# SBUF row length and start offset of the normalised-activation tiles and the weight-ring tiles

A Trainium2 kernel in Tile, reviewed for correctness before it was run.

## The reference

~~~python
import numpy as np
import jax, jax.numpy as jnp
from jax import lax
D_MODEL = 1024
BATCH = 1
SEQ = 512
DEPTH = 1
POOL_WINDOWS = (2, 4, 8, 16)
N_POOL_GROUPS = len(POOL_WINDOWS)
POOL_GROUP = D_MODEL // 8
POOL_WIDTH = POOL_GROUP * N_POOL_GROUPS
HEAD_DIM = 64
N_HEADS = D_MODEL // HEAD_DIM
N_KV_GROUPS = 2
HEADS_PER_GROUP = N_HEADS // N_KV_GROUPS
ATTN_WIDTH = N_HEADS * HEAD_DIM
N_NSA_BRANCHES = 3
KV_WIDTH = N_NSA_BRANCHES * 2 * N_KV_GROUPS * HEAD_DIM
CMP_BLOCK = 32
CMP_STRIDE = 16
CMP_HIDDEN = 128
SLC_BLOCK = 64
SLC_TOP_N = 8
WINDOW = 512
Q_BLOCK = 32
ROPE_THETA = 10000.0
SCALE = HEAD_DIM ** -0.5
FORCE_BONUS = 1000.0
NEG_INF = -1e30
N_MERGE = 2
OFF_Q = POOL_WIDTH
OFF_KV = OFF_Q + ATTN_WIDTH
OFF_NSA_G = OFF_KV + KV_WIDTH
OFF_MERGE_G = OFF_NSA_G + N_NSA_BRANCHES * N_HEADS
IN_WIDTH = OFF_MERGE_G + N_MERGE * D_MODEL
D_FF = 2752
CONV_WIDTH = 3
EPS = 1e-6
kernel_name = "hybrid_pool_nsa_convffn"
def rms_norm(x, w):
    xf = x.astype(jnp.float32)
    y = xf * lax.rsqrt(jnp.mean(xf * xf, axis=-1, keepdims=True) + EPS)
    return (y * w.astype(jnp.float32)).astype(x.dtype)
def rope(x, pos):
    half = HEAD_DIM // 2
    freqs = ROPE_THETA ** (-jnp.arange(half, dtype=jnp.float32) / half)
    ang = pos.astype(jnp.float32)[:, None] * freqs[None, :]
    shp = (1, pos.shape[0]) + (1,) * (x.ndim - 3) + (half,)
    cos = jnp.cos(ang).reshape(shp)
    sin = jnp.sin(ang).reshape(shp)
    xf = x.astype(jnp.float32)
    x1, x2 = xf[..., :half], xf[..., half:]
    return jnp.concatenate([x1 * cos - x2 * sin, x2 * cos + x1 * sin], axis=-1).astype(x.dtype)
def masked_softmax(s, mask):
    s = jnp.where(mask, s.astype(jnp.float32), NEG_INF)
    p = jax.nn.softmax(s, axis=-1)
    return jnp.where(mask, p, 0.0)
def pool_mixer(u, pool_w, pool_scale):
    B, S, _ = u.shape
    ug = u.reshape(B, S, N_POOL_GROUPS, POOL_GROUP).astype(jnp.float32)
    c = jnp.pad(jnp.cumsum(ug, axis=1), ((0, 0), (1, 0), (0, 0), (0, 0)))
    t = jnp.arange(S)
    outs = []
    for gi, w in enumerate(POOL_WINDOWS):
        lo = jnp.maximum(t + 1 - w, 0)
        cnt = jnp.minimum(t + 1, w).astype(jnp.float32)
        outs.append((c[:, 1:, gi] - c[:, lo, gi]) / cnt[None, :, None])
    pooled = jnp.stack(outs, axis=2) - ug
    y = jnp.einsum('bsgc,gcd->bsgd', pooled.astype(u.dtype), pool_w)
    return y.reshape(B, S, POOL_WIDTH) * pool_scale
def compress(k, pos_emb, w1, b1, w2):
    B, S = k.shape[0], k.shape[1]
    n_cmp = (S - CMP_BLOCK) // CMP_STRIDE + 1
    idx = np.arange(n_cmp)[:, None] * CMP_STRIDE + np.arange(CMP_BLOCK)[None, :]
    blk = k[:, idx] + pos_emb[None, None, :, None, :]
    flat = jnp.moveaxis(blk, 3, 2).reshape(B, n_cmp, N_KV_GROUPS, CMP_BLOCK * HEAD_DIM)
    hid = jax.nn.gelu(flat @ w1 + b1)
    return hid @ w2
def nsa_attention(q, k, v, nsa_g, cmp_pos, cmp_w1, cmp_b1, cmp_w2):
    B, S = q.shape[0], q.shape[1]
    k_c, k_s, k_w = k[:, :, 0], k[:, :, 1], k[:, :, 2]
    v_c, v_s, v_w = v[:, :, 0], v[:, :, 1], v[:, :, 2]
    k_cmp = compress(k_c, cmp_pos[0], cmp_w1[0], cmp_b1[0], cmp_w2[0])
    v_cmp = compress(v_c, cmp_pos[1], cmp_w1[1], cmp_b1[1], cmp_w2[1])
    n_cmp = k_cmp.shape[1]
    cmp_end = jnp.asarray(np.arange(n_cmp) * CMP_STRIDE + CMP_BLOCK - 1, dtype=jnp.int32)
    n_slc = S // SLC_BLOCK
    n_sel = min(SLC_TOP_N, n_slc)
    ci = np.arange(n_cmp)[:, None]
    sj = np.arange(n_slc)[None, :]
    overlap = jnp.asarray(((ci * CMP_STRIDE < (sj + 1) * SLC_BLOCK) &
                           (ci * CMP_STRIDE + CMP_BLOCK > sj * SLC_BLOCK)).astype(np.float32))
    ks_blk = k_s.reshape(B, n_slc, SLC_BLOCK, N_KV_GROUPS, HEAD_DIM).transpose(0, 3, 1, 2, 4)
    vs_blk = v_s.reshape(B, n_slc, SLC_BLOCK, N_KV_GROUPS, HEAD_DIM).transpose(0, 3, 1, 2, 4)
    pad = ((0, 0), (WINDOW, 0), (0, 0), (0, 0))
    kw_pad = jnp.pad(k_w, pad)
    vw_pad = jnp.pad(v_w, pad)
    b_ix = jnp.arange(B)[:, None, None, None]
    g_ix = jnp.arange(N_KV_GROUPS)[None, :, None, None]
    blk_ids = jnp.arange(n_slc)
    def chunk(args):
        qc, gc, start = args
        tq = start + jnp.arange(Q_BLOCK)
        qg = qc.reshape(B, Q_BLOCK, N_KV_GROUPS, HEADS_PER_GROUP, HEAD_DIM)
        s_c = jnp.einsum('bqghd,bngd->bghqn', qg, k_cmp)
        p_c = masked_softmax(s_c, cmp_end[None, :] <= tq[:, None])
        o_c = jnp.einsum('bghqn,bngd->bqghd', p_c.astype(v_cmp.dtype), v_cmp)
        imp = jnp.einsum('bghqn,nj->bgqj', p_c, overlap)
        cur = tq // SLC_BLOCK
        forced = ((blk_ids[None] == 0) | (blk_ids[None] == cur[:, None]) |
                  (blk_ids[None] == cur[:, None] - 1)).astype(jnp.float32)
        valid_b = blk_ids[None] * SLC_BLOCK <= tq[:, None]
        score = jnp.where(valid_b, imp + FORCE_BONUS * forced, NEG_INF)
        _, idx = lax.top_k(score, n_sel)
        kg = ks_blk[b_ix, g_ix, idx]
        vg = vs_blk[b_ix, g_ix, idx]
        m_tok = n_sel * SLC_BLOCK
        kpos = idx[..., None] * SLC_BLOCK + jnp.arange(SLC_BLOCK)
        mask_s = (kpos <= tq[None, None, :, None, None]).reshape(B, N_KV_GROUPS, 1, Q_BLOCK, m_tok)
        s_s = jnp.einsum('bqghd,bgqnld->bghqnl', qg, kg).reshape(B, N_KV_GROUPS, HEADS_PER_GROUP, Q_BLOCK, m_tok)
        p_s = masked_softmax(s_s, mask_s)
        o_s = jnp.einsum('bghqm,bgqmd->bqghd', p_s.astype(vg.dtype),
                         vg.reshape(B, N_KV_GROUPS, Q_BLOCK, m_tok, HEAD_DIM))
        kw = lax.dynamic_slice_in_dim(kw_pad, start, Q_BLOCK + WINDOW, axis=1)
        vw = lax.dynamic_slice_in_dim(vw_pad, start, Q_BLOCK + WINDOW, axis=1)
        kp = start - WINDOW + jnp.arange(Q_BLOCK + WINDOW)
        dist = tq[:, None] - kp[None, :]
        mask_w = (dist >= 0) & (dist < WINDOW) & (kp[None, :] >= 0)
        s_w = jnp.einsum('bqghd,bkgd->bghqk', qg, kw)
        p_w = masked_softmax(s_w, mask_w)
        o_w = jnp.einsum('bghqk,bkgd->bqghd', p_w.astype(vw.dtype), vw)
        gc = gc.reshape(B, Q_BLOCK, N_KV_GROUPS, HEADS_PER_GROUP, N_NSA_BRANCHES)
        o = gc[..., 0:1] * o_c + gc[..., 1:2] * o_s + gc[..., 2:3] * o_w
        return o.reshape(B, Q_BLOCK, ATTN_WIDTH)
    n_q = S // Q_BLOCK
    q_chunks = q.reshape(B, n_q, Q_BLOCK, N_HEADS, HEAD_DIM).transpose(1, 0, 2, 3, 4)
    g_chunks = nsa_g.reshape(B, n_q, Q_BLOCK, N_HEADS, N_NSA_BRANCHES).transpose(1, 0, 2, 3, 4)
    starts = jnp.arange(n_q, dtype=jnp.int32) * Q_BLOCK
    out = lax.map(chunk, (q_chunks, g_chunks, starts))
    return out.transpose(1, 0, 2, 3).reshape(B, S, ATTN_WIDTH)
def token_mixer(h, w_in, pool_w, pool_scale, q_norm_w, k_norm_w, cmp_pos, cmp_w1, cmp_b1,
                cmp_w2, w_pool_br, w_attn_br, w_o):
    B, S, _ = h.shape
    z = h @ w_in
    u_pool = z[..., :OFF_Q]
    q = z[..., OFF_Q:OFF_KV].reshape(B, S, N_HEADS, HEAD_DIM)
    kv = z[..., OFF_KV:OFF_NSA_G].reshape(B, S, N_NSA_BRANCHES, 2, N_KV_GROUPS, HEAD_DIM)
    nsa_g = jax.nn.sigmoid(z[..., OFF_NSA_G:OFF_MERGE_G].astype(jnp.float32)).astype(h.dtype)
    nsa_g = nsa_g.reshape(B, S, N_HEADS, N_NSA_BRANCHES)
    merge_g = jax.nn.sigmoid(z[..., OFF_MERGE_G:].astype(jnp.float32)).astype(h.dtype)
    merge_g = merge_g.reshape(B, S, N_MERGE, D_MODEL)
    pos = jnp.arange(S)
    q = rope(rms_norm(q, q_norm_w), pos) * SCALE
    k = rope(rms_norm(kv[:, :, :, 0], k_norm_w[:, None, :]), pos)
    v = kv[:, :, :, 1]
    y_pool = pool_mixer(u_pool, pool_w, pool_scale) @ w_pool_br
    y_attn = nsa_attention(q, k, v, nsa_g, cmp_pos, cmp_w1, cmp_b1, cmp_w2) @ w_attn_br
    merged = merge_g[:, :, 0] * y_pool + merge_g[:, :, 1] * y_attn
    return merged @ w_o
def conv_ffn(h, w_up, conv_w, conv_b, w_down):
    S = h.shape[1]
    u = h @ w_up
    up = jnp.pad(u, ((0, 0), (CONV_WIDTH - 1, 0), (0, 0)))
    c = conv_b + conv_w[0] * up[:, 0:S]
    for tap in range(1, CONV_WIDTH):
        c = c + conv_w[tap] * up[:, tap:tap + S]
    gate, val = jnp.split(c, 2, axis=-1)
    return (jax.nn.silu(gate) * val) @ w_down
def setup_inputs(seed: int = 0) -> dict:
    key = jax.random.key(seed)
    ks = jax.random.split(key, 20)
    f32 = jnp.float32
    nrm = lambda k, shape, s: jax.random.normal(k, shape, f32) * s
    L = DEPTH
    return {
        "x": jax.random.normal(ks[0], (BATCH, SEQ, D_MODEL), f32),
        "attn_norm_w": 1.0 + nrm(ks[1], (L, D_MODEL), 0.05),
        "w_in": nrm(ks[2], (L, D_MODEL, IN_WIDTH), D_MODEL ** -0.5),
        "pool_w": nrm(ks[3], (L, N_POOL_GROUPS, POOL_GROUP, POOL_GROUP), POOL_GROUP ** -0.5),
        "pool_scale": 1.0 + nrm(ks[4], (L, POOL_WIDTH), 0.1),
        "q_norm_w": 1.0 + nrm(ks[5], (L, HEAD_DIM), 0.05),
        "k_norm_w": 1.0 + nrm(ks[6], (L, N_NSA_BRANCHES, HEAD_DIM), 0.05),
        "cmp_pos": nrm(ks[7], (L, 2, CMP_BLOCK, HEAD_DIM), 0.5),
        "cmp_w1": nrm(ks[8], (L, 2, CMP_BLOCK * HEAD_DIM, CMP_HIDDEN), (CMP_BLOCK * HEAD_DIM) ** -0.5),
        "cmp_b1": nrm(ks[9], (L, 2, CMP_HIDDEN), 0.02),
        "cmp_w2": nrm(ks[10], (L, 2, CMP_HIDDEN, HEAD_DIM), CMP_HIDDEN ** -0.5),
        "w_pool_br": nrm(ks[11], (L, POOL_WIDTH, D_MODEL), POOL_WIDTH ** -0.5),
        "w_attn_br": nrm(ks[12], (L, ATTN_WIDTH, D_MODEL), ATTN_WIDTH ** -0.5),
        "w_o": nrm(ks[13], (L, D_MODEL, D_MODEL), D_MODEL ** -0.5),
        "ffn_norm_w": 1.0 + nrm(ks[14], (L, D_MODEL), 0.05),
        "w_up": nrm(ks[15], (L, D_MODEL, 2 * D_FF), D_MODEL ** -0.5),
        "conv_w": nrm(ks[16], (L, CONV_WIDTH, 2 * D_FF), CONV_WIDTH ** -0.5),
        "conv_b": nrm(ks[17], (L, 2 * D_FF), 0.02),
        "w_down": nrm(ks[18], (L, D_FF, D_MODEL), D_FF ** -0.5),
    }
def reference(x, attn_norm_w, w_in, pool_w, pool_scale, q_norm_w, k_norm_w, cmp_pos, cmp_w1,
              cmp_b1, cmp_w2, w_pool_br, w_attn_br, w_o, ffn_norm_w, w_up, conv_w, conv_b, w_down):
    for l in range(DEPTH):
        h = rms_norm(x, attn_norm_w[l])
        x = x + token_mixer(h, w_in[l], pool_w[l], pool_scale[l], q_norm_w[l], k_norm_w[l],
                            cmp_pos[l], cmp_w1[l], cmp_b1[l], cmp_w2[l], w_pool_br[l],
                            w_attn_br[l], w_o[l])
        h = rms_norm(x, ffn_norm_w[l])
        x = x + conv_ffn(h, w_up[l], conv_w[l], conv_b[l], w_down[l])
    return x
_drawn_inputs = setup_inputs
def setup_inputs(seed=0):
    import zlib
    import numpy as np
    out = dict(_drawn_inputs(seed))
    spreads = {}
    factors = {'q_norm_w': 8.0, 'k_norm_w': 8.0, 'cmp_b1': 8.0, 'conv_b': 4.252}
    for name, (base, spread) in spreads.items():
        noise = np.random.default_rng([zlib.crc32(name.encode()), seed]).standard_normal(out[name].shape)
        drawn = base * np.exp(spread * noise) if base else spread * noise
        out[name] = __import__('jax').numpy.asarray(drawn.astype(out[name].dtype))
    for name, factor in factors.items():
        out[name] = (out[name] * factor).astype(out[name].dtype)
    return out
~~~

## The kernel before

This version passed the check below.

~~~python
import math
from contextlib import ExitStack
import ml_dtypes
import numpy as np
import concourse.bass as bass
import concourse.tile as tile
from concourse import mybir
from concourse._compat import with_exitstack
F32 = mybir.dt.float32
F32R = mybir.dt.float32r
BF16 = mybir.dt.bfloat16
AF = mybir.ActivationFunctionType
ALU = mybir.AluOpType
AX = mybir.AxisListType
PSUM = bass.MemoryType.PSUM
P = 128
S = 512
D = 1024
NB = S // P
KC = D // P
DH = 64
NH = 16
DFF = 2752
NFT = 43
NG = 22
EPS = 1e-6
NEG = -1e30
_PAR = [
    ("ident", 128), ("fn", 8), ("psc", 4), ("conv", NFT * 4), ("b1", 2), ("vrow", 1),
    ("cos", 128), ("sin", 128), ("nw", 256), ("pos", 32), ("icnt", 64),
]
_OFF = {}
_o = 0
for _n, _w in _PAR:
    _OFF[_n] = (_o, _w)
    _o += _w
NPAR = _o
NKEEP = _OFF["cos"][0]
PBASE = [0, 128, 384, 768]
TBASE = [0, 512, 1024, 896]
TGROUPS = ((0,), (1, 3), (2,))
NCAUS = 1280
PBB = 3
DEPTH = 1
NF1 = 8
NPRE = 2
SB = 3
SHORT = 0
PW = 1
RW = "tile"
ORD = 0
SQE = (0, 1, 0, 1, 0, 0, 1, 1)
TW = (0,) * 6
PIW = (1,) * 4
POW = (0,) * 4
HB = 6
KQ = 3
CW = 1
TAIL = 5
KCAST = (1, 0, 0, 0, 0, 0, 0, 0)
WARM = 15
WKN = {0: 1, 1: 3, 2: 2, 4: 2}
START = ((2, 2, 2, 2), (1, 1, 1, 1))
SS = (0, 0, 0, 0)
ST = (1, 1, 1)
@with_exitstack
def layer(ctx: ExitStack, tc: tile.TileContext, par, masks, xT, w_kva, w_tm, w_fm, w_pl, w_pbr,
          w_ab, w_o, w_up, w_dn, w_dl, cw1, cw2, outT):
    nc = tc.nc
    v, a, g, pe = nc.vector, nc.scalar, nc.gpsimd, nc.tensor
    cnt = [0]
    def nm(s):
        cnt[0] += 1
        return f"{s}{cnt[0]}"
    def pool(stack, name, **kw):
        return stack.enter_context(tc.tile_pool(name=name, bufs=1, **kw))
    def r32(ap):
        return ap.bitcast(F32)
    def split(hi, lo, src, scale=None, eng=None, cast=None):
        if scale is None:
            if cast is None:
                a.activation(hi, src, AF.Copy)
            else:
                cast.tensor_copy(hi, src)
            (eng or v).tensor_tensor(lo, src, r32(hi), ALU.subtract)
        else:
            a.activation(hi, src, AF.Copy, scale=scale)
            v.scalar_tensor_tensor(lo, src, scale, r32(hi), ALU.mult, ALU.subtract)
    def mm3(ps, pairs, first=True, last=True):
        n = len(pairs)
        for i, ((sh, sl), (mh_, ml_)) in enumerate(pairs):
            pe.matmul(ps, sh, mh_, start=first and i == 0, stop=False)
            pe.matmul(ps, sh, ml_, start=False, stop=False)
            pe.matmul(ps, sl, mh_, start=False, stop=last and i == n - 1)
    cp = pool(ctx, "cp")
    xp = pool(ctx, "xp")
    ypp = pool(ctx, "ypp")
    wr = pool(ctx, "wr")
    mix = ExitStack()
    qo = pool(mix, "qo")
    kvp = pool(mix, "kvp")
    psg = pool(ctx, "psg", space=PSUM)
    kv = ExitStack()
    pss = pool(kv, "pss", space=PSUM)
    pst = pool(kv, "pst", space=PSUM)
    pso = pool(kv, "pso", space=PSUM)
    preq = ExitStack()
    pp = pool(preq, "pp")
    pre = ExitStack()
    p1 = pool(pre, "p1", side="right")
    def bank(p, tag, name, bufs):
        return p.tile([P, S], F32, tag=tag, name=nm(name), bufs=bufs)
    bank_g = lambda n: bank(psg, "g", n, 2)
    bank_s = lambda n: bank(pss, "s", n, SB)
    bank_t = lambda n: bank(pst, "t", n, 5 - SB)
    bank_o = lambda n: bank(pso, "o", n, 1)
    if WARM:
        wu = p1.tile([P, 256], BF16, name="wu")
        v.memset(wu, 0.0)
        wps = bank_o("wu")
        for _ in range(WARM):
            pe.matmul(wps[:, :256], wu[:, :P], wu, start=True, stop=True)
    class Ring:
        def __init__(self, p, half, bufs):
            self.p, self.half, self.bufs = p, half, bufs
        def __call__(self, src, w, n, eng=None, cast=None):
            st = self.p.tile([P, 1024], F32, tag="st", name=nm("st"), bufs=self.bufs[0])
            nc.sync.dma_start(st[:, :n * w], src)
            out = []
            per = self.half // w
            for i in range(0, n, per):
                m = min(per, n - i)
                hi = self.p.tile([P, self.half], F32R, tag="hi", name=nm("hi"), bufs=self.bufs[1])
                lo = self.p.tile([P, self.half], F32R, tag="lo", name=nm("lo"), bufs=self.bufs[1])
                split(hi[:, :m * w], lo[:, :m * w], st[:, i * w:(i + m) * w], eng=eng, cast=cast)
                out += [(hi[:, j * w:(j + 1) * w], lo[:, j * w:(j + 1) * w]) for j in range(m)]
            return out
    ring = Ring(wr, 512, (2, 6))
    pk = cp.tile([P, NKEEP], F32, name="pk")
    pl_ = p1.tile([P, NPAR - NKEEP], F32, name="pl_")
    def pv(n):
        o, w = _OFF[n]
        return pk[:, o:o + w] if o < NKEEP else pl_[:, o - NKEEP:o - NKEEP + w]
    ident = pv("ident")
    fn, psc, b1 = pv("fn"), pv("psc"), pv("b1")
    conv = pv("conv").rearrange("p (t c) -> p t c", c=4)
    eps = cp.tile([P, 1], F32, name="eps")
    g.memset(eps, EPS)
    ones = cp.tile([P, P], F32R, name="ones")
    ones_f = p1.tile([P, P], F32, name="ones_f")
    g.memset(ones_f, 1.0)
    g.tensor_copy(ones, ones_f)
    rstd = cp.tile([P, NB], F32, name="rstd")
    nrstd = cp.tile([P, NB], F32, name="nrstd")
    rstdb = cp.tile([P, S], F32, name="rstdb")
    def norm_scales(ssum, rt, p, banks, bufs=6):
        sh = p.tile([P, S], F32R, tag="t2k", name=nm("sh"), bufs=bufs)
        sl = p.tile([P, S], F32R, tag="t2k", name=nm("sl"), bufs=bufs)
        split(sh, sl, ssum)
        ps = banks[0]("nsum")
        pe.matmul(ps, ones, sh, start=True, stop=False)
        pe.matmul(ps, ones, sl, start=False, stop=True)
        sr = p.tile([P, S], F32, tag="t2k", name=nm("sr"), bufs=bufs)
        a.activation(sr, ps, AF.Sqrt, bias=eps, scale=1.0 / D)
        tp = banks[1]("ntp")
        for b in range(NB):
            pe.transpose(tp[:, b * P:(b + 1) * P], sr[:, b * P:(b + 1) * P], ident)
        v.reciprocal(rt, tp.rearrange("p (b q) -> p b q", q=P)[:, :, 0])
        bp = banks[2]("nbp")
        for b in range(NB):
            pe.matmul(bp[:, b * P:(b + 1) * P], rt[:, b:b + 1].to_broadcast([P, P]), ident, start=True, stop=True)
        v.tensor_copy(rstdb, bp)
    def sq_add(ssum, src, k, p, eng, bufs=6):
        if k == 0:
            a.activation(ssum, src, AF.Square)
        else:
            sq = p.tile([P, S], F32, tag="t2k", name=nm("sq"), bufs=bufs)
            a.activation(sq, src, AF.Square)
            eng.tensor_tensor(ssum, ssum, sq, ALU.add)
    hh = [xp.tile([P, S], F32R, tag=f"hh{k}", name=f"hh{k}") for k in range(KC)]
    hl = [xp.tile([P, S], F32R, tag=f"hl{k}", name=f"hl{k}") for k in range(KC)]
    KHL = kvp.tile([P, 2, 2, 2, S], F32R, name="KHL")
    V2 = [[kvp.tile([P, 2, P], F32R, name=f"V2{b}{t}") for t in range(NB)] for b in range(2)]
    Kc = kvp.tile([P, 608], F32R, name="Kc")
    g.memset(r32(Kc), 0.0)
    Vc = kvp.tile([P, 2, P], F32R, name="Vc")
    gt = kvp.tile([P, NB, 48], F32, name="gt")
    ssum = p1.tile([P, S], F32, tag="t2k", name="ssum", bufs=6)
    kva = [bank_g("ka"), bank_g("ka"), bank_t("ka"), bank_t("ka")]
    wk = []
    for k in range(KC):
        if k == 0:
            xa = ypp.tile([P, KC + S], F32, tag="yp0", name="x0")
            nc.sync.dma_start(xa, xT[:, :KC + S])
            an, xs = xa[:, :KC], xa[:, KC:]
            an_ = p1.tile([P, KC], F32, name="an")
            v.tensor_copy(an_, an)
        else:
            xs = ypp.tile([P, S], F32, tag=f"yp{k}", name=f"x{k}")
            nc.sync.dma_start(xs, xT[:, KC + k * S:KC + (k + 1) * S])
        if k in WKN:
            nk = WKN[k]
            wk += ring(w_kva[:, len(wk) * 304:(len(wk) + nk) * 304], 304, nk, cast=KCAST[k] and v or None)
        if k == 3:
            nc.sync.dma_start(pk, par[:, :NKEEP])
        if k == KC - 1:
            nc.sync.dma_start(pl_, par[:, NKEEP:])
        split(hh[k], hl[k], xs, (an_ if k else an)[:, k:k + 1])
        sq_add(ssum, xs, k, p1, SQE[k] and v or g)
        for t in range(NB):
            tt = slice(t * P, (t + 1) * P)
            pe.matmul(kva[t][:, :304], hh[k][:, tt], wk[k][0], start=k == 0, stop=False)
            pe.matmul(kva[t][:, :304], hl[k][:, tt], wk[k][0], start=False, stop=False)
            pe.matmul(kva[t][:, :304], hh[k][:, tt], wk[k][1], start=False, stop=k == KC - 1)
    for t in range(NB):
        raw = ypp.tile([P, S], F32, tag=f"yp{t}", name=f"raw{t}")
        (a.copy if t % 2 else v.tensor_copy)(raw[:, :304], kva[t][:, :304])
        kva[t] = raw
    norm_scales(ssum, rstd, p1, (bank_o, bank_o, bank_o))
    v.tensor_scalar(nrstd, rstd, -1.0, None, ALU.mult)
    tabC, tabS = [None] * 4, [None] * 4
    nw = pv("nw").rearrange("p (s d) -> p s d", d=DH)
    wq = p1.tile([P, DH], F32, name="wq")
    g.tensor_scalar(wq, nw[:, 0], DH ** -0.5, None, ALU.mult)
    cos = pv("cos").rearrange("p (b d) -> p b d", d=32)
    sin = pv("sin").rearrange("p (b d) -> p b d", d=32)
    for i in (1, 2, 3, 0):
        tp_ = pp if i == 0 else p1
        C = tp_.tile([P, NB, DH], F32, name=f"C{i}")
        T = tp_.tile([P, NB, DH], F32, name=f"T{i}")
        w = wq if i == 0 else nw[:, i]
        wn = p1.tile([P, 32], F32, name=f"wn{i}")
        g.tensor_scalar(wn, w[:, 32:64], -1.0, None, ALU.mult)
        for h in range(2):
            wb = w[:, 32 * h:32 * h + 32].unsqueeze(1).to_broadcast([P, NB, 32])
            g.tensor_tensor(C[:, :, 32 * h:32 * h + 32], cos, wb, ALU.mult)
        g.tensor_tensor(T[:, :, 0:32], sin, wn.unsqueeze(1).to_broadcast([P, NB, 32]), ALU.mult)
        g.tensor_tensor(T[:, :, 32:64], sin, w[:, 0:32].unsqueeze(1).to_broadcast([P, NB, 32]), ALU.mult)
        tabC[i], tabS[i] = C, T
    mk = cp.tile([P, 2 * S], BF16, name="mk")
    nc.sync.dma_start(mk, masks)
    mcaus, mcmp = mk[:, :S], mk[:, S:]
    def head_norm_rope(ps, n, t, tab):
        def sc():
            return pp.tile([P, 4, DH], F32, tag="h1k", name=nm("h"), bufs=HB)
        x_, y_, z_ = sc(), sc(), sc()
        x_, y_, z_ = x_[:, :n], y_[:, :n], z_[:, :n]
        a.activation(x_, ps, AF.Copy, scale=rstd[:, t:t + 1])
        a.activation(y_, x_, AF.Square)
        ss = pp.tile([P, 4], F32, tag="hss", name=nm("hss"), bufs=4)
        v.tensor_reduce(ss[:, :n], y_, AX.X, ALU.add)
        a.activation(ss[:, :n], ss[:, :n], AF.Sqrt, bias=eps, scale=1.0 / DH)
        for h in range(2):
            s_, d_ = 32 * (1 - h), 32 * h
            g.tensor_tensor(z_[:, :, d_:d_ + 32], x_[:, :, s_:s_ + 32],
                            tabS[tab][:, t, d_:d_ + 32].unsqueeze(1).to_broadcast([P, n, 32]), ALU.mult)
        v.tensor_tensor(y_, x_, tabC[tab][:, t].unsqueeze(1).to_broadcast([P, n, DH]), ALU.mult)
        v.tensor_tensor(y_, y_, z_, ALU.add)
        rs = pp.tile([P, 4], F32, tag="hrs", name=nm("hrs"), bufs=4)
        v.reciprocal(rs[:, :n], ss[:, :n])
        v.tensor_tensor(y_, y_, rs[:, :n].unsqueeze(2).to_broadcast([P, n, DH]), ALU.mult)
        return y_
    def tok_gemm(ws, n):
        for t in range(NB):
            ps = bank_s("tg")
            tt = slice(t * P, (t + 1) * P)
            for k, (H, L) in enumerate(ws):
                pe.matmul(ps[:, :n], hh[k][:, tt], H, start=k == 0, stop=False)
                pe.matmul(ps[:, :n], hl[k][:, tt], H, start=False, stop=False)
                pe.matmul(ps[:, :n], hh[k][:, tt], L, start=False, stop=k == KC - 1)
            yield t, ps
    def tm_weights(i):
        return ring(w_tm[:, i, :1024], 256, 4, TW[i] and g) + ring(w_tm[:, i, 1024:], 256, 4, TW[i] and g)
    heads = lambda ap: ap.rearrange("p (h d) -> p h d", d=DH)
    kcd = [[p1.tile([P, 2, DH], F32, name=f"kcd{i}{t}") for t in range(NB)] for i in range(2)]
    for t, ps in enumerate(kva):
        kr = head_norm_rope(heads(ps[:, 0:128]), 2, t, 1)
        g.tensor_copy(kcd[0][t], kr[:, 0:2])
        a.activation(kcd[1][t], heads(ps[:, 128:256]), AF.Copy, scale=rstd[:, t:t + 1])
        a.activation(gt[:, t], ps[:, 256:304], AF.Copy, scale=nrstd[:, t:t + 1])
    def kv_group(b):
        for t, ps in tok_gemm(tm_weights(b), 256):
            vin = heads(ps[:, 128:256])
            vh = V2[b][t][:, :, 0:DH]
            a.activation(vh, vin, AF.Copy, scale=rstd[:, t:t + 1])
            v.scalar_tensor_tensor(V2[b][t][:, :, DH:P], vin, rstd[:, t:t + 1], r32(vh), ALU.mult, ALU.subtract)
            kr = head_norm_rope(heads(ps[:, 0:128]), 2, t, 2 + b)
            HL = pp.tile([P, 2, 2, 2, DH], F32R, tag="kq", name=nm("kd"), bufs=KQ)
            krb = kr[:, 0:2].unsqueeze(2).to_broadcast([P, 2, 2, DH])
            a.activation(HL[:, 0], krb, AF.Copy)
            v.tensor_tensor(HL[:, 1], krb, r32(HL[:, 0]), ALU.subtract)
            tp = bank_t("kt")
            for j in range(2):
                for G in range(2):
                    o = (2 * j + G) * P
                    pe.transpose(tp[:, o:o + P], r32(HL[:, j, G]).rearrange("p a d -> p (a d)"), ident)
            a.activation(KHL[:, b].rearrange("p j G s -> p (j G) s")[:, :, t * P:(t + 1) * P],
                         tp.rearrange("p (c q) -> p c q", q=P), AF.Copy)
    QP = [None] * 8
    def q_group(gq):
        qp = [qo.tile([P, 2, S], F32R, tag="qo", name=nm("qp"), bufs=8) for _ in range(2)]
        QP[2 * gq:2 * gq + 2] = qp
        for t, ps in tok_gemm(tm_weights(2 + gq), 256):
            qr = head_norm_rope(heads(ps[:, :256]), 4, t, 0)
            d2 = pp.tile([P, 4, 2, DH], F32R, tag="kq", name=nm("qd"), bufs=KQ)
            a.activation(d2[:, :, 0], qr, AF.Copy)
            v.tensor_tensor(d2[:, :, 1], qr, r32(d2[:, :, 0]), ALU.subtract)
            tp = bank_t("qt")
            for h in range(4):
                pe.transpose(tp[:, h * P:(h + 1) * P], r32(d2[:, h]).rearrange("p a d -> p (a d)"), ident)
            t4 = tp.rearrange("p (h q) -> p h q", q=P)
            tt = slice(t * P, (t + 1) * P)
            a.activation(qp[0][:, :, tt], t4[:, 0:2], AF.Copy)
            v.tensor_copy(qp[1][:, :, tt], t4[:, 2:4])
    def fm_tile(ws, ht, hl_):
        ps = bank_g("fm")
        mm3(ps, [(w, (ht[k], hl_[k])) for k, w in enumerate(ws)])
        return ps
    ypool = [None] * 8
    plh, pll = [None] * 4, [None] * 4
    pld = [None] * 4
    def t2k(n, dt=F32):
        return p1.tile([P, S], dt, tag="t2k", name=nm(n), bufs=6)
    def pool_in(gi):
        w = 2 << gi
        ps = fm_tile(ring(w_fm[gi], P, KC, PIW[gi] and g), hh, hl)
        u = t2k("pu")
        v.tensor_tensor(u, ps, rstdb, ALU.mult)
        cur = u
        for s_ in range(gi + 1):
            sh = 1 << s_
            nx = t2k("pa")
            g.tensor_copy(nx[:, :sh], cur[:, :sh])
            g.tensor_tensor(nx[:, sh:], cur[:, sh:], cur[:, :S - sh], ALU.add)
            cur = nx
        ic = pv("icnt")[:, 16 * gi:16 * gi + 16]
        g.tensor_tensor(cur[:, :16], cur[:, :16], ic, ALU.mult)
        v.scalar_tensor_tensor(u, cur, 1.0 / w, u, ALU.mult, ALU.subtract)
        pt_ = qo.tile([P, 2, S], F32R, tag="qo", name=nm("pli"), bufs=8)
        split(pt_[:, 0], pt_[:, 1], u)
        pld[gi] = pt_
    def pool_mix():
        st = t2k("plw")
        wl = [t2k("plw", F32R) for _ in range(2)]
        nc.sync.dma_start(st, w_pl)
        split(wl[0], wl[1], st)
        for gi in range(4):
            ps2 = bank_g("pl")
            sl = slice(gi * P, gi * P + P)
            mm3(ps2, [((wl[0][:, sl], wl[1][:, sl]), (pld[gi][:, 0], pld[gi][:, 1]))])
            pt_ = qo.tile([P, 2, S], F32R, tag="qo", name=nm("plo"), bufs=8)
            plh[gi], pll[gi] = pt_[:, 0], pt_[:, 1]
            split(plh[gi], pll[gi], ps2, psc[:, gi:gi + 1])
    def pool_out(c):
        ws = ring(w_pbr[c], P, 8, POW[c] and g)
        for j in range(2):
            ps = bank_g("pb")
            mm3(ps, [(ws[2 * k + j], (plh[k], pll[k])) for k in range(4)])
            yp = ypp.tile([P, S], F32, tag=f"yp{2 * c + j}", name=f"yp{2 * c + j}")
            a.activation(yp, ps, AF.Copy, scale=0.5)
            ypool[2 * c + j] = yp
    Xs = [None, None]
    cx = [None, None]
    def cmp_in(i):
        XX = p1.tile([P, 2, 3, 528], F32R, tag="X", name=nm("X"))
        Xs[i] = XX
        g.memset(r32(XX), 0.0)
        X = (XX[:, 0], XX[:, 1])
        split(X[0][:, 2, 0:32:2], X[1][:, 2, 0:32:2], pv("pos")[:, 16 * i:16 * i + 16])
        for G in range(2):
            tp = bank_t("ct")
            for t in range(NB):
                dup = p1.tile([P, 2, DH], F32, tag="dup", name=nm("dup"), bufs=3)
                g.tensor_copy(dup, kcd[i][t][:, G].unsqueeze(1).to_broadcast([P, 2, DH]))
                pe.transpose(tp[:, t * P:(t + 1) * P], dup.rearrange("p a d -> p (a d)"), ident)
            for lo_, dst, src in ((0, slice(0, S), slice(0, S)), (64, slice(0, S - 1), slice(1, S))):
                rr = slice(lo_, lo_ + 64)
                split(X[0][rr, G, dst], X[1][rr, G, dst], tp[rr, src])
    def cmp_hid(i):
        X = Xs[i]
        hp = bank_g("hp")
        hv = hp[:, :192].rearrange("p (j g n) -> p j g n", j=2, n=32)
        for c in range(2):
            for p_, (wh, wl) in enumerate(ring(cw1[i, :, c * 1024:(c + 1) * 1024], P, 8, CW and g)):
                q_ = 8 * c + p_
                mv = X[:, :, :, 2 * q_:2 * q_ + 497:16]
                pe.matmul(hv, wh, mv, start=q_ == 0, stop=False)
                pe.matmul(hv[:, 0], wl, mv[:, 0], start=False, stop=q_ == 15)
        hs = pp.tile([P, 96], F32, tag="hs", name=nm("hs"))
        v.tensor_copy(hs, hp[:, 96:192])
        v.tensor_tensor(hs, hs, hp[:, :96], ALU.add)
        bias = pp.tile([P, 1], F32, tag="cb", name=nm("cb"))
        v.tensor_tensor(bias, hs[:, 64:65], b1[:, i:i + 1], ALU.add)
        cx[i] = pp.tile([P, 64], F32, name=f"cx{i}")
        v.tensor_scalar(cx[i], hs[:, 0:64], bias, None, ALU.add)
    def cmp_out(i):
        x_ = cx[i]
        y_ = pp.tile([P, 64], F32, tag="cy", name=nm("cy"))
        v.tensor_tensor(y_, x_, x_, ALU.mult)
        v.tensor_scalar(y_, y_, 0.044715, 1.0, ALU.mult, ALU.add)
        v.tensor_tensor(y_, y_, x_, ALU.mult)
        a.activation(y_, y_, AF.Tanh, scale=math.sqrt(2.0 / math.pi))
        v.tensor_scalar(x_, x_, 0.5, None, ALU.mult)
        v.scalar_tensor_tensor(x_, y_, 1.0, x_, ALU.add, ALU.mult)
        w2 = pp.tile([P, 2, DH], F32, tag="w2", name=nm("w2"))
        nc.sync.dma_start(w2[:, 0], cw2[i])
        wd = [pp.tile([P, 2, DH], F32R, tag=f"w2d{j}", name=nm("w2d")) for j in range(2)]
        split(wd[0], wd[1], w2[:, 0:1].to_broadcast([P, 2, DH]))
        kp = bank_o("kp")
        if i == 0:
            hd = [pp.tile([P, 64], F32R, name=f"hd{j}") for j in range(2)]
            split(hd[0], hd[1], x_)
            mm3(kp[:, :64], [([t_.rearrange("p a d -> p (a d)") for t_ in wd], hd)])
            for G in range(2):
                o = 96 + 256 * G
                split(Kc[:, o:o + 32], Kc[:, o + 128:o + 160], kp[:, 32 * G:32 * G + 32])
        else:
            hd = [pp.tile([P, 2, 4, 32], F32R, name=f"hv{j}") for j in range(2)]
            xb = x_.rearrange("p (g n) -> p g n", n=32).unsqueeze(2).to_broadcast([P, 2, 4, 32])
            split(hd[0], hd[1], xb)
            for G in range(2):
                s2 = [t_[:, G].rearrange("p r n -> p (r n)") for t_ in hd]
                mm3(kp[:, G * DH:(G + 1) * DH], [(s2, (wd[0][:, 0], wd[1][:, 0]))])
            split(Vc[:, :, 0:DH], Vc[:, :, DH:P], heads(kp[:, :P]))
    def sig2(ps, z):
        v.tensor_tensor(z, ps, rstdb, ALU.mult)
        a.activation(z, z, AF.Tanh, scale=0.5)
        return z
    def f_g0(c, ps, p):
        z = sig2(ps, p.tile([P, S], F32, tag="zg", name=nm("zg")))
        v.scalar_tensor_tensor(ypool[c], z, 1.0, ypool[c], ALU.add, ALU.mult)
    kv_group(0)
    for gi in range(4):
        pool_in(gi)
    kv_group(1)
    cmp_in(0)
    q_group(0)
    pool_mix()
    q_group(1)
    cmp_hid(0)
    cmp_in(1)
    pool_out(0)
    pool_out(1)
    q_group(2)
    pool_out(2)
    pool_out(3)
    cmp_hid(1)
    pre.close()
    q_group(3)
    mid = ExitStack()
    mp = pool(mid, "mp", side="right")
    for c in range(NPRE):
        f_g0(c, fm_tile(ring(w_fm[4 + c], P, KC), hh, hl), mp)
    cmp_out(0)
    cmp_out(1)
    mid.close()
    gf = gt.rearrange("p b c -> p (b c)")
    a.activation(gf, gf, AF.Exp)
    v.tensor_scalar(gf, gf, 1.0, None, ALU.add)
    v.reciprocal(gf, gf)
    gth = gt.rearrange("p b (h c) -> p b h c", c=3)
    preq.close()
    sg = pool(mix, "sg")
    at = ExitStack()
    ap_ = pool(at, "ap", side="right", reuse_waits=RW)
    sg1 = [None] * 8
    def f_g1(c, ps, p):
        sg1[c] = sg.tile([P, S], F32, name=f"sg{c}")
        sig2(ps, sg1[c])
    PARTS = 8
    SLOTS = 2 * NH * (sum(SS) + sum(ST)) + sum(map(sum, START)) - (START[1][0] if len(START) > 1 else 0) - SHORT
    tiles = [(f_g0, c, 4 + c) for c in range(NPRE, 8)] + [(f_g1, c, 12 + c) for c in range(NF1)]
    fetched = {}
    def fetch(n):
        if n < len(tiles) and n not in fetched:
            fetched[n] = ring(w_fm[tiles[n][2]], P, KC, g if PW else None)
    slots, parts = [0], [0]
    def slot(n, after):
        for _ in range(n):
            slots[0] += 1
            fill(min(slots[0], SLOTS) * (len(tiles) * PARTS - TAIL) // SLOTS, after)
    def fill(upto, after):
        for p_ in range(parts[0], upto):
            parts[0] += 1
            t, part = divmod(p_, PARTS)
            with tc.issue_after(after.ins):
                if part == 0:
                    fetch(t)
                    fetched[t] = (fetched[t], bank_g("fm"))
                ws, ps = fetched[t]
                per = KC // PARTS
                ks = range(part * per, (part + 1) * per)
                mm3(ps, [(ws[k], (hh[k], hl[k])) for k in ks], first=part == 0, last=part == PARTS - 1)
            if part == 2:
                fetch(t + 1)
            if part == PARTS - 1:
                tiles[t][0](tiles[t][1], ps, ap_)
    class Cmp:
        def __init__(self, h0):
            self.h0 = h0
        def score(self):
            G = self.h0 // 8
            ps = bank_s("sc")
            for r in range(4):
                q_ = QP[(self.h0 + r) // 2][:, r % 2]
                for j in range(2):
                    o = 96 + 128 * (2 * G + j) - 32 * r
                    pe.matmul(ps, Kc[:, o:o + P], q_, start=r == 0 and j == 0, stop=r == 3 and j == 1)
            self.st = ap_.tile([P, S], F32, tag="ce", name=nm("cst"))
            v.tensor_tensor(self.st, ps, mcmp, ALU.add)
        def soft(self):
            tq = bank_s("scq")
            for i in range(NB):
                pe.transpose(tq[:, i * P:(i + 1) * P], self.st[:, i * P:(i + 1) * P], ident)
            s3 = tq.rearrange("p (b n) -> p b n", n=32)
            nm_ = ap_.tile([P, 16], F32, tag="cnm", name=nm("cnm"))
            v.tensor_reduce(nm_, s3, AX.X, ALU.max, negate=True)
            e = ap_.tile([P, 16, 32], F32, tag="ce", name=nm("ce"))
            v.tensor_tensor(e, s3, nm_.unsqueeze(2).to_broadcast([P, 16, 32]), ALU.add)
            a.activation(e, e, AF.Exp)
            sm = ap_.tile([P, NB, 4], F32, tag="csm", name=nm("csm"))
            v.tensor_reduce(sm.rearrange("p b h -> p (b h)"), e, AX.X, ALU.add)
            v.reciprocal(sm, sm)
            v.tensor_tensor(sm, sm, gth[:, :, self.h0:self.h0 + 4, 0], ALU.mult)
            v.tensor_scalar(sm[:, 0], sm[:, 0], pv("vrow"), None, ALU.mult)
            smb = sm.rearrange("p b h -> p (b h)").unsqueeze(2).to_broadcast([P, 16, 32])
            g.tensor_tensor(e, e, smb, ALU.mult)
            self.e = e
        def turn(self):
            tps = bank_t("pct")
            for i in range(NB):
                pe.transpose(tps[:, i * P:(i + 1) * P], self.e[:, 4 * i:4 * i + 4].rearrange("p h n -> p (h n)"), ident)
            self.out = [ap_.tile([P, S], F32R, tag=f"pc{j}", name=nm("pc")) for j in range(2)]
            split(self.out[0], self.out[1], tps)
    work = {}
    def scores(u):
        h, b = u // 2, u % 2
        G = h // 8
        if b == 0:
            for w in (u, u + 1):
                work[w] = (ap_.tile([P, NCAUS], F32, tag="pb", name=nm("pb"), bufs=PBB),
                           ap_.tile([P, NB], F32, tag="sm", name=nm("sm"), bufs=4),
                           ap_.tile([P, NB], F32, tag="nm", name=nm("nm"), bufs=4))
        pb, sm, nm_ = work[u]
        def soft(w, i, ps):
            n = (i + 1) * P
            pb, sm, nm_ = work[w]
            p_ = pb[:, PBASE[i]:PBASE[i] + n]
            v.tensor_tensor_reduce(p_, ps, mcaus[:, S - n:], -1.0, 3e38, ALU.add, ALU.min, nm_[:, i:i + 1])
            a.activation(p_, p_, AF.Exp, bias=nm_[:, i:i + 1], scale=-1.0, accum_out=sm[:, i:i + 1])
        for i in range(b, NB):
            n = (i + 1) * P
            ps = bank_s("ss")
            q_ = QP[h // 2][:, h % 2, i * P:(i + 1) * P]
            both = i == 0
            out = ps[:, :2 * n].rearrange("p (b s) -> p b s", b=2) if both else ps[:, :n]
            k_ = [KHL[:, :, j, G, :n] if both else KHL[:, b, j, G, :n] for j in range(2)]
            pe.matmul(out, q_, k_[0], start=True, stop=False)
            last = pe.matmul(out, q_, k_[1], start=False, stop=True)
            slot(SS[i] + (START[u][i] if u < len(START) else 0), last)
            if both:
                soft(u, i, ps[:, :n])
                soft(u + 1, i, ps[:, n:2 * n])
            else:
                soft(u, i, ps[:, :n])
        v.reciprocal(sm, sm)
        v.tensor_tensor(sm, sm, gth[:, :, h, 1 + b], ALU.mult)
        for i in range(NB):
            n = (i + 1) * P
            g.tensor_tensor(pb[:, PBASE[i]:PBASE[i] + n], pb[:, PBASE[i]:PBASE[i] + n],
                            sm[:, i:i + 1].to_broadcast([P, n]), ALU.mult)
        return pb
    oh, ol = [None] * 8, [None] * 8
    def values(u, pb, pc):
        h, b = u // 2, u % 2
        G, r = h // 8, h % 4
        ph = ap_.tile([P, NCAUS], F32R, tag="pth", name=nm("pth"), bufs=2)
        pl = ap_.tile([P, NCAUS], F32R, tag="ptl", name=nm("ptl"), bufs=2)
        if b == 0:
            cur["op"] = bank_o("op")
        op = cur["op"]
        for js in TGROUPS:
            tp = bank_t("tp")
            o = TBASE[js[0]]
            n = 0
            for j in js:
                for i in range(j, NB):
                    last = pe.transpose(tp[:, n:n + P], pb[:, PBASE[i] + j * P:PBASE[i] + (j + 1) * P], ident)
                    n += P
            slot(ST[TGROUPS.index(js)], last)
            split(ph[:, o:o + n], pl[:, o:o + n], tp[:, :n])
            for j in js:
                w = (NB - j) * P
                for part, pt_ in enumerate((ph, pl)):
                    pe.matmul(op[:, j * P:], V2[b][j][:, G], pt_[:, TBASE[j]:TBASE[j] + w],
                              start=b == 0 and j == 0 and part == 0, stop=False)
        if b == 0:
            return
        for part in range(2):
            last = pe.matmul(op, Vc[32 * r:32 * r + 32, G], pc.out[part][32 * r:32 * r + 32], start=False,
                             stop=part == 1)
        if u == NU - 1:
            fill(len(tiles) * PARTS, last)
        if h % 2 == 0:
            cur["of"] = ap_.tile([P, S], F32, tag="of", name=nm("of"))
        of = cur["of"]
        rr = slice(64 * (h % 2), 64 * (h % 2) + 64)
        a.activation(of[rr], op[:64], AF.Copy)
        v.tensor_tensor(of[rr], op[64:128], of[rr], ALU.add)
        if h % 2:
            ot = qo.tile([P, 2, S], F32R, tag="qo", name=nm("oT"), bufs=8)
            oh[h // 2], ol[h // 2] = ot[:, 0], ot[:, 1]
            split(oh[h // 2], ol[h // 2], of)
    cur = {}
    NU = 2 * NH
    pcs = [Cmp(4 * q_) for q_ in range(4)]
    fetch(0)
    pbs = [None] * NU
    for u in range(NU + DEPTH):
        if u == ORD:
            pcs[0].score()
            pcs[0].soft()
        if u < NU:
            pbs[u] = scores(u)
        if u == max(ORD, DEPTH - 1):
            pcs[0].turn()
        w = u - DEPTH
        if w >= 0:
            values(w, pbs[w], pcs[w // 8])
            nq = w // 8 + 1
            if nq < 4:
                if w % 8 == 4:
                    pcs[nq].score()
                elif w % 8 == 5:
                    pcs[nq].soft()
                elif w % 8 == 7:
                    pcs[nq].turn()
    at.close()
    kv.close()
    post = ExitStack()
    pq = pool(post, "pq", side="right")
    psm = pool(ctx, "psm", space=PSUM)
    mh = [pq.tile([P, S], F32R, name=f"mh{c}") for c in range(8)]
    ml = [pq.tile([P, S], F32R, name=f"ml{c}") for c in range(8)]
    def fm2(src, ht, hl_):
        ps = bank(psm, "m", "fm", 6)
        mm3(ps, [(w, (ht[k], hl_[k])) for k, w in enumerate(ring(src, P, KC))])
        return ps
    for c in range(8):
        if c < NF1:
            z = sg1[c]
        else:
            z = sig2(fm2(w_fm[12 + c], hh, hl), pq.tile([P, S], F32, tag="zg", name=nm("zg"), bufs=2))
        ya = fm2(w_ab[c], oh, ol)
        v.scalar_tensor_tensor(z, z, 1.0, ya, ALU.add, ALU.mult)
        v.scalar_tensor_tensor(z, z, 0.5, ypool[c], ALU.mult, ALU.add)
        split(mh[c], ml[c], z)
    x1 = [ypp.tile([P, S], F32, tag=f"yp{c}", name=f"x1_{c}") for c in range(8)]
    h2h = [xp.tile([P, S], F32R, tag=f"hh{k}", name=f"h2h{k}") for k in range(KC)]
    h2l = [xp.tile([P, S], F32R, tag=f"hl{k}", name=f"h2l{k}") for k in range(KC)]
    ssum = pq.tile([P, S], F32, name="ssum2")
    rt2 = cp.tile([P, NB], F32, name="rt2")
    for c in range(8):
        nc.sync.dma_start(x1[c], xT[:, KC + c * S:KC + (c + 1) * S])
    for c in range(8):
        ps = fm2(w_o[c], mh, ml)
        v.tensor_tensor(x1[c], ps, x1[c], ALU.add)
        split(h2h[c], h2l[c], x1[c], fn[:, c:c + 1])
        sq_add(ssum, x1[c], c, pq, g, 4)
    norm_scales(ssum, rt2, pq, (bank_g, bank_g, bank_g), 4)
    post.close()
    mix.close()
    fp = pool(ctx, "fp")
    gh = [fp.tile([P, S], F32R, name=f"gh{j}") for j in range(NG - 1)]
    gl = [fp.tile([P, S], F32R, name=f"gl{j}") for j in range(NG - 1)]
    gs = fp.tile([P, S], F32R, name="gs")
    def conv_tile(t):
        ps = fm2(w_up[t], h2h, h2l)
        u = fp.tile([P, S], F32, tag="u", name=nm("u"), bufs=2)
        v.tensor_tensor(u, ps, rstdb, ALU.mult)
        c = fp.tile([P, S], F32, tag="c", name=nm("c"), bufs=3)
        a.activation(c, u, AF.Identity, bias=conv[:, t, 3:4], scale=conv[:, t, 2:3])
        v.scalar_tensor_tensor(c[:, 1:], u[:, :S - 1], conv[:, t, 1:2], c[:, 1:], ALU.mult, ALU.add)
        v.scalar_tensor_tensor(c[:, 2:], u[:, :S - 2], conv[:, t, 0:1], c[:, 2:], ALU.mult, ALU.add)
        return c
    for j in range(NG):
        if j == 0:
            c = conv_tile(0)
            rows = 64
            cv = fp.tile([P, S], F32, tag="c", name=nm("cv"), bufs=3)
            a.activation(cv[:64], c[64:128], AF.Copy)
            cg = c
        else:
            cg = conv_tile(2 * j - 1)
            cv = conv_tile(2 * j)
            rows = P
        a.activation(cg[:rows], cg[:rows], AF.Silu)
        v.tensor_tensor(cg[:rows], cg[:rows], cv[:rows], ALU.mult)
        if j == 0:
            split(gs[:64], gs[64:], cg[:64])
        else:
            split(gh[j - 1], gl[j - 1], cg)
    wlh = fp.tile([P, 1024], F32R, name="wlh")
    wll = fp.tile([P, 1024], F32R, name="wll")
    wls = wr.tile([P, 1024], F32, tag="st", name="wls", bufs=ring.bufs[0])
    for h in range(2):
        nc.sync.dma_start(wls[64 * h:64 * h + 64], w_dl)
    split(wlh, wll, wls)
    for c in range(8):
        sl = slice(c * P, (c + 1) * P)
        cols = [slice(0, S)] if c < 7 else [slice(h * S // 2, (h + 1) * S // 2) for h in range(2)]
        banks = [bank(psm, "m", "dn", 6) for _ in cols]
        ws = []
        for q_ in range(3):
            ws += ring(w_dn[c, :, q_ * 896:(q_ + 1) * 896], P, 7)
            if q_ < 2:
                for ps, cs in zip(banks, cols):
                    mm3(ps[:, cs], [(ws[k], (gh[k][:, cs], gl[k][:, cs])) for k in range(7 * q_, 7 * q_ + 7)],
                        first=q_ == 0, last=False)
        for ps, cs in zip(banks, cols):
            mm3(ps[:, cs], [(ws[k], (gh[k][:, cs], gl[k][:, cs])) for k in range(14, 21)], first=False, last=False)
            pe.matmul(ps[:, cs], wlh[:, sl], gs[:, cs], start=False, stop=False)
            pe.matmul(ps[:, cs], wll[:64, sl], gs[:64, cs], start=False, stop=True)
            o = fp.tile([P, S], F32, tag="o", name=nm("o"), bufs=2)
            v.tensor_tensor(o[:, cs], ps[:, cs], x1[c][:, cs], ALU.add)
            nc.sync.dma_start(outT[sl, cs], o[:, cs])
def _tables():
    t = np.arange(S)
    half = DH // 2
    fr = (np.float32(10000.0) ** (-np.arange(half, dtype=np.float32) / np.float32(half))).astype(np.float32)
    ang = (t.astype(np.float32)[:, None] * fr[None, :]).astype(np.float32)
    blk = lambda m: m.reshape(NB, P, -1).transpose(1, 0, 2).reshape(P, -1).astype(np.float32)
    q = np.arange(P)
    icnt = np.ones((4, 16), np.float32)
    for gi in range(4):
        w = 2 << gi
        icnt[gi] = w / np.minimum(np.arange(16) + 1, w)
    return {
        "ident": np.eye(P, dtype=np.float32),
        "cos": blk(np.cos(ang.astype(np.float64))),
        "sin": blk(np.sin(ang.astype(np.float64))),
        "icnt": np.broadcast_to(icnt.reshape(1, 64), (P, 64)),
        "vrow": (q >= 31).astype(np.float32)[:, None],
    }
def _masks():
    q, t, n = np.arange(P), np.arange(S), np.arange(32)
    md = np.where(q[None, :] <= q[:, None], 0.0, NEG)
    mc = np.where((n[:, None] * 16 + 31 <= t[None, :]) & (n < 31)[:, None], 0.0, NEG)
    return np.concatenate([np.zeros((P, S - P)), md, np.tile(mc, (4, 1))], axis=1).astype(ml_dtypes.bfloat16)
def _layout(inp):
    f = {k: np.asarray(x) for k, x in inp.items()}
    one = lambda n: f[n][0]
    def kmaj(w):
        n = w.shape[1]
        return w.reshape(-1, P, n).transpose(1, 0, 2).reshape(P, -1)
    def tiles(w, n=P):
        return np.stack([kmaj(w[:, c:c + n]) for c in range(0, w.shape[1], n)])
    par = _tables()
    nw = np.concatenate([one("q_norm_w")[None], one("k_norm_w")]).reshape(1, 256)
    par["nw"] = np.broadcast_to(nw, (P, 256))
    par["fn"] = one("ffn_norm_w").reshape(KC, P).T
    par["psc"] = one("pool_scale").reshape(4, P).T
    par["b1"] = one("cmp_b1").T
    par["pos"] = one("cmp_pos").reshape(2, 16, P).transpose(2, 0, 1).reshape(P, 32)
    cols = [np.r_[2688:2752, 5440:5504]]
    for j in range(21):
        cols += [np.arange(j * P, (j + 1) * P), DFF + np.arange(j * P, (j + 1) * P)]
    cols = np.concatenate(cols)
    cw = np.concatenate([one("conv_w"), one("conv_b")[None]])[:, cols]
    par["conv"] = cw.reshape(4, NFT, P).transpose(2, 1, 0).reshape(P, -1)
    par = np.concatenate([np.asarray(par[n], np.float32).reshape(P, w) for n, w in _PAR], axis=1)
    w_in = one("w_in")
    dn = one("w_down")
    d = {
        "par": par,
        "masks": _masks(),
        "xT": np.concatenate([one("attn_norm_w").reshape(KC, P).T, kmaj(f["x"][0].T)], axis=1),
        "w_kva": kmaj(np.concatenate([w_in[:, 1536:1792], w_in[:, 2304:2352]], axis=1)),
        "w_tm": np.stack([kmaj(w_in[:, c:c + 256]) for c in (1792, 2048, 512, 768, 1024, 1280)], axis=1),
        "w_fm": tiles(np.concatenate([w_in[:, 0:512], w_in[:, 2352:4400]], axis=1)),
        "w_pl": one("pool_w").transpose(1, 0, 2).reshape(P, 512),
        "w_pbr": tiles(one("w_pool_br"), 256),
        "w_ab": tiles(one("w_attn_br")),
        "w_o": tiles(one("w_o")),
        "w_up": tiles(one("w_up")[:, cols]),
        "w_dn": tiles(dn[:2688]),
        "w_dl": dn[2688:],
        "cw1": np.stack([kmaj(w) for w in one("cmp_w1")]),
        "cw2": one("cmp_w2"),
    }
    return {k: np.ascontiguousarray(x) for k, x in d.items()}
def kernel(**inputs):
    import concourse.bacc as bacc
    from concourse.bass_utils import run_bass_kernel_spmd
    arrays = {f"in_{k}": x for k, x in _layout(inputs).items()}
    nc = bacc.Bacc("TRN2", target_bir_lowering=False, num_devices=1)
    args = [nc.dram_tensor(n, x.shape, mybir.dt.from_np(x.dtype), kind="ExternalInput").ap()
            for n, x in arrays.items()]
    out = nc.dram_tensor("out_0", (D, S), F32, kind="ExternalOutput").ap()
    with tile.TileContext(nc, schedule_with_timeline_sim=True) as tc:
        layer(tc, *args, out)
    r = run_bass_kernel_spmd(nc, [arrays], core_ids=[0])
    return np.ascontiguousarray(r.results[0]["out_0"].T)[None]
~~~

## The change

The change alters where the matmul operands sit in each SBUF row. Every hi and lo weight tile of the ring gets eight spare fp32 columns. The `hh`/`hl` activation tiles, and their second use as `h2h`/`h2l`, come from a helper `placed` that allocates `S + 8` columns and returns a 512-column view starting at column 0 or 4. The arithmetic and instruction order are meant to stay as they were, with only the operand addresses moving.

~~~diff
--- before.py
+++ after.py
@@ -129,10 +129,10 @@
             out = []
             per = self.half // w
             for i in range(0, n, per):
                 m = min(per, n - i)
-                hi = self.p.tile([P, self.half], F32R, tag="hi", name=nm("hi"), bufs=self.bufs[1])
-                lo = self.p.tile([P, self.half], F32R, tag="lo", name=nm("lo"), bufs=self.bufs[1])
+                hi = self.p.tile([P, self.half + 8], F32R, tag="hi", name=nm("hi"), bufs=self.bufs[1])
+                lo = self.p.tile([P, self.half + 8], F32R, tag="lo", name=nm("lo"), bufs=self.bufs[1])
                 split(hi[:, :m * w], lo[:, :m * w], st[:, i * w:(i + m) * w], eng=eng, cast=cast)
                 out += [(hi[:, j * w:(j + 1) * w], lo[:, j * w:(j + 1) * w]) for j in range(m)]
             return out
     ring = Ring(wr, 512, (2, 6))
@@ -176,10 +176,13 @@
         else:
             sq = p.tile([P, S], F32, tag="t2k", name=nm("sq"), bufs=bufs)
             a.activation(sq, src, AF.Square)
             eng.tensor_tensor(ssum, ssum, sq, ALU.add)
-    hh = [xp.tile([P, S], F32R, tag=f"hh{k}", name=f"hh{k}") for k in range(KC)]
-    hl = [xp.tile([P, S], F32R, tag=f"hl{k}", name=f"hl{k}") for k in range(KC)]
+    def placed(n, k):
+        o = 4 * (k // 4)
+        return xp.tile([P, S + 8], F32R, tag=f"{n}{k}", name=f"{n}{k}")[:, o:o + S]
+    hh = [placed("hh", k) for k in range(KC)]
+    hl = [placed("hl", k) for k in range(KC)]
     KHL = kvp.tile([P, 2, 2, 2, S], F32R, name="KHL")
     V2 = [[kvp.tile([P, 2, P], F32R, name=f"V2{b}{t}") for t in range(NB)] for b in range(2)]
     Kc = kvp.tile([P, 608], F32R, name="Kc")
     g.memset(r32(Kc), 0.0)
@@ -655,10 +658,10 @@
         v.scalar_tensor_tensor(z, z, 1.0, ya, ALU.add, ALU.mult)
         v.scalar_tensor_tensor(z, z, 0.5, ypool[c], ALU.mult, ALU.add)
         split(mh[c], ml[c], z)
     x1 = [ypp.tile([P, S], F32, tag=f"yp{c}", name=f"x1_{c}") for c in range(8)]
-    h2h = [xp.tile([P, S], F32R, tag=f"hh{k}", name=f"h2h{k}") for k in range(KC)]
-    h2l = [xp.tile([P, S], F32R, tag=f"hl{k}", name=f"h2l{k}") for k in range(KC)]
+    h2h = [placed("hh", k) for k in range(KC)]
+    h2l = [placed("hl", k) for k in range(KC)]
     ssum = pq.tile([P, S], F32, name="ssum2")
     rt2 = cp.tile([P, NB], F32, name="rt2")
     for c in range(8):
         nc.sync.dma_start(x1[c], xT[:, KC + c * S:KC + (c + 1) * S])
~~~

## The check

The check is the build for the chip, then a run in the instruction-level simulator with its race detector on. The run must end, and the outputs must be finite and agree with the reference within bounds. The ways it can end:

A. it passes
B. a data race: two accesses to the same memory (SBUF, PSUM or DRAM) that nothing orders, a PSUM bank conflict among them
C. a semaphore race: a wait that different increments can meet, or an increment or clear that is not ordered with a wait and can change what the wait sees
D. deadlock or hang: instructions wait on each other for ever, whether the build finds the cycle, the simulator stops, or the run times out
E. NaN or inf turns up in an output or on the way
F. wrong values: finite, but they differ from the reference by more than the check allows
G. a read of memory that was never written or still holds another tile's data, or an access out of bounds
H. the build refuses the kernel: no space, an operand or instruction that the hardware rules do not allow, or a check of the builder such as low-precision accumulation
I. the chip stops the program with an error

## The review, before the run

**Views and shapes.** `placed` returns `[:, o:o + S]` with `o` equal to 0 or 4, so the last column is at most 516 of 520. Every consumer slices inside 512 columns (`hh[k][:, tt]`, or the whole view in `mm3`). The ring still writes and reads only `:m * w`, at most 512 columns. The pad columns are never read, so no unwritten bytes reach an engine.

**Dtype and alignment.** `r32(hi)` now bitcasts a sliced view. The ring already did this with `hi[:, :m * w]`, and both dtypes are 4 bytes. An offset of 16 bytes is a multiple of the element size. The partition step is still one row.

**Ordering.** Tags and buffer counts are unchanged: one slot per `hh{k}`/`hl{k}`, six each for `hi` and `lo`. The second `placed("hh", k)` reuses its slot after the last reader, as before. With the tags, buffer counts and instruction order unchanged and no semaphore written by hand, B, C and D gain no new source. PSUM banks are untouched: 2 + 3 + 2 + 1 = 8 during attention, and 2 + 6 = 8 afterwards.

**Names.** The second pair was called `h2h{k}`/`h2l{k}`. It now repeats `hh{k}`/`hl{k}`. Every other explicit name in the kernel is unique, mostly through `nm`. If the builder wants unique tile names, it stops here.

**Numerics.** The same values pass through the same instructions, so nothing new arises for E or F.

**SBUF space.** This is the place that deserves the least trust. The pools are packed tightly, and the change adds bytes to two pools that live for the whole kernel. Bytes per partition, with tiles rounded to 32 bytes:

- `cp`: 1280 + 32 + 512 + 32 + 32 + 2048 + 2048 + 32 = 6016.
- `xp`: 16 × 2048 = 32768 before, 16 × 2080 = 33280 after.
- `ypp`: 2080 + 7 × 2048 = 16416.
- `wr`: 8192 + 12 × 2048 = 32768 before, 8192 + 12 × 2080 = 33152 after.
- `qo`: 8 × 4096 = 32768.
- `kvp`: 16384 + 8192 + 2432 + 1024 + 768 = 28800.

The common base is 149536 before and 150432 after, a growth of 896 bytes.

Per phase, after the change:

- Projection adds `pp` (about 19872) and `p1` (about 40992), giving about 211296.
- The merge phase adds `sg` (16384) and `pq` (43008), giving 209824.
- The FFN phase drops `qo`, `kvp` and `sg` and adds `fp` (110592), giving 199456.
- Attention adds `sg` (16384) and `ap_`.

The `ap_` pool holds these tiles:

- `zg` 2048, `ce` 2048, `cnm` and `csm` 128
- `pc0`/`pc1` 4096
- `pb` 3 × 5120 = 15360
- `sm` and `nm` 256
- `pth`/`ptl` 4 × 5120 = 20480
- `of` 2048

That is 46464 in all. Attention therefore needs 212384 before and 213280 after.

The Trainium skill's SBUF page gives 224 KiB active per partition on trn2, less a 16 KiB descriptor scratch. That leaves about 208 KiB, or 212992 bytes. The old version fits with 608 bytes to spare. The new one is over by 288.

Dropping the 32-byte rounding of the small tiles recovers only about 220 bytes, which still leaves an excess of roughly 64. `mp`, `pp` and `p1` are already closed at this point (`pre.close()`, `mid.close()`, `preq.close()`), so none of them is counted. `sg` on the left and `ap_` on the right are both open with the whole base, and nothing closes before `at.close()`.

The tight fit also matches the existing code, which makes `cst` and `ce` share one `ce` slot and limits `pb` to three. The remaining doubt is whether the usable limit is exactly 212992.

Chances: A 0.15, B 0.01, C 0.005, D 0.01, E 0.005, F 0.01, G 0.01, H 0.795, I 0.005.

Forecast: H.

## The result

The version was refused by the build.

~~~text
ValueError: Not enough space for pool "ap" with 45.375 kb per partition, max_allocated=0 in MemoryType.SB. There was 44.9375 kb per partition left
  Pool allocated at kernel.py:76
  line 804, in kernel: layer(tc, *args, out)
~~~

## The repair

A later version passed the same check. Against the failing version:

~~~diff
--- before.py
+++ after.py
@@ -131,7 +131,7 @@
             for i in range(0, n, per):
                 m = min(per, n - i)
                 hi = self.p.tile([P, self.half + 8], F32R, tag="hi", name=nm("hi"), bufs=self.bufs[1])
-                lo = self.p.tile([P, self.half + 8], F32R, tag="lo", name=nm("lo"), bufs=self.bufs[1])
+                lo = self.p.tile([P, self.half], F32R, tag="lo", name=nm("lo"), bufs=self.bufs[1])
                 split(hi[:, :m * w], lo[:, :m * w], st[:, i * w:(i + m) * w], eng=eng, cast=cast)
                 out += [(hi[:, j * w:(j + 1) * w], lo[:, j * w:(j + 1) * w]) for j in range(m)]
             return out
@@ -178,6 +178,8 @@
             a.activation(sq, src, AF.Square)
             eng.tensor_tensor(ssum, ssum, sq, ALU.add)
     def placed(n, k):
+        if n == "hl":
+            return xp.tile([P, S], F32R, tag=f"{n}{k}", name=f"{n}{k}")
         o = 4 * (k // 4)
         return xp.tile([P, S + 8], F32R, tag=f"{n}{k}", name=f"{n}{k}")[:, o:o + S]
     hh = [placed("hh", k) for k in range(KC)]
~~~

## Which parts matter

Each of these was run through the same check:

- only the part of the repair at lines 134 to 134 (from `lo = self.p.tile([P, self.half + 8], F32R, tag="lo", name=nm("lo"), bu`) of the failing version: was refused by the build, as before
- only the part of the repair at lines 181 to 181 (from `o = 4 * (k // 4)`) of the failing version: was refused by the build, as before

## Why

**The fault.** Four kinds of tile grew. The ring's `hi` and `lo` tiles became `[P, self.half + 8]`. Every `hh`/`hl` tile became `xp.tile([P, S + 8], F32R, ...)` inside `placed`. Eight fp32 columns are 32 bytes per partition for each slot.

- `wr`: six slots of `hi` and six of `lo`, 12 × 32 = 384 bytes.
- `xp`: eight tags `hh0`..`hh7` and eight `hl0`..`hl7`, 16 × 32 = 512 bytes.
- Together: 896 bytes per partition.

`wr` and `xp` are opened on `ctx`, so the growth is present in every phase. It becomes fatal in attention. There `cp`, `xp`, `ypp`, `wr`, `qo`, `kvp` and `sg` are all held on one side, and `ap_ = pool(at, "ap", side="right", reuse_waits=RW)` must fit in what remains.

**The message.** The pool needs 45.375 kb, which is 46464 bytes. Its tags add up to that:

- `zg`, `ce` and `of`: 3 × 2048
- `cnm` and `csm`: 2 × 64
- `pc0` and `pc1`: 2 × 2048
- `pb`: 3 × 5120
- `sm` and `nm`: 8 × 32
- `pth` and `ptl`: 4 × 5120

The space left was 44.9375 kb, or 46016 bytes. The shortfall is 448 bytes. Taking off the 896 added bytes, the version before the change had 46912 bytes left, so 448 to spare. The change used that reserve and overdrew it by the same amount. `ap` itself did not change; it is only the pool that no longer fits.

**The repair.** It removes two of the four enlargements:

- `lo = self.p.tile([P, self.half], F32R, tag="lo", ...)` returns 6 × 32 = 192 bytes.
- `if n == "hl":` with its plain `[P, S]` tile returns 8 × 32 = 256 bytes. It covers both uses of the tags, since `h2l` also comes from `placed("hl", k)`.

The sum is 448 bytes, exactly the shortfall. By this arithmetic the repaired version fits with nothing to spare.

The runs of the parts agree. The `lo` line alone leaves 448 − 192 = 256 bytes missing. The `hl` branch alone leaves 448 − 256 = 192 bytes missing. Each was refused, so both are needed.

This is a cure: the demand for SBUF really falls. No check is switched off. The price is that the `lo` and `hl` tiles lose their padding, while `hi` and `hh` keep theirs.

**Not involved.** The 16-byte start offset `o = 4 * (k // 4)` survives for `hh` in the passing version. So do the repeated names `hh{k}` and `hl{k}`, now used for the second pair as well. Neither causes a refusal.

**Not settled.** Adding the 150432-byte base, the 16384 bytes of `sg` and the 46016 bytes left gives 212832, which is 160 below 208 KiB. The printed evidence does not show where those 160 bytes go: a slightly lower limit, or padding of small tiles or pools. The shortfall comes from the message alone, so it does not depend on this. Other savings of at least 448 bytes in the pools open at that point should also let `ap` fit; not run.

## On a chip

The refusal comes at the build, so no program exists that could do harm on a chip. The limit is not an invention of the checker: the Trainium skill's SBUF page gives about 208 KiB usable per partition on trn2 after the descriptor scratch, and the base, `sg` and `ap` add up to slightly more than that. What would happen if the pools were placed past the limit anyway is not shown.

## The review in hindsight

The review was right. The step that decided it was to add up the pools by phase instead of checking only the two that changed. It found that "Attention therefore needs 212384 before and 213280 after" and named `ap_` beside the whole base as the place that overflows. Its 46464 bytes for `ap` is exactly the 45.375 kb of the message, and its 896 bytes of growth is consistent with the repair and the runs of its parts.

The margins were off. "The old version fits with 608 bytes to spare. The new one is over by 288" took the limit as exactly 212992. The message gives 448 bytes short, and therefore 448 to spare before. The review did name that limit as its remaining doubt.

The suspicion that "If the builder wants unique tile names, it stops here" is closed by the repaired version, which repeats the names and passes.

## What to carry to other kernels

When a change pads or widens the largest tile of a tag, multiply the bytes that this adds to the slot, after rounding to 32 bytes in SBUF, by the number of slots (tags times `bufs`). Charge the total to every phase in which the pool is open, not only to the phase that uses the tile. A long-lived pool that grows can make a different, unchanged pool fail to fit, so find the fullest phase and its spare bytes first. Here 32 bytes per slot over 28 slots overran a reserve of 448 bytes.
